# A change to a kernel

A Trainium2 kernel in Tile. Each change is traced through the code before it is run; then its result is given, and at the end why.

## The inputs

From the reference program:

~~~python
D_MODEL = 1024
BATCH = 1
SEQ = 1024
DEPTH = 2
GRID_W = 64
CTX_LEN = 256
N_MIXERS = 2
D_FF = 4 * D_MODEL
CONV_W = 3
ML_HEADS = 8
ML_DV = D_MODEL // ML_HEADS
ML_DQK = ML_DV // 2
ML_QK_COLS = 2 * ML_HEADS * ML_DQK
ML_QKV_COLS = ML_QK_COLS + ML_HEADS * ML_DV
ML_PROJ_COLS = ML_QKV_COLS + ML_HEADS * ML_DV
ML_CHUNK = 128
EPS = 1e-6
N_CONV_LAYERS = (DEPTH + N_MIXERS - 1) // N_MIXERS
N_MLSTM_LAYERS = DEPTH // N_MIXERS
kernel_name = 'hybrid_shortconv_mlstm_dit'
_drawn_inputs = setup_inputs
def setup_inputs(seed: int = 0) -> dict:
    key = jax.random.key(seed)
    ks = jax.random.split(key, 20)
    f32 = jnp.float32
    def nrm(k, shape, fan_in):
        return jax.random.normal(k, shape, f32) * (fan_in ** -0.5)
    x = jax.random.normal(ks[0], (BATCH, SEQ, D_MODEL), f32)
    c = jax.random.normal(ks[1], (BATCH, D_MODEL), f32)
    ctx = jax.random.normal(ks[2], (BATCH, CTX_LEN, D_MODEL), f32)
    c_ctx = jax.random.normal(ks[3], (D_MODEL,), f32)
    norm_w = 1.0 + 0.02 * jax.random.normal(ks[4], (DEPTH, 4, D_MODEL), f32)
    mod_w = nrm(ks[5], (DEPTH, D_MODEL, 6 * D_MODEL), D_MODEL)
    mod_b = 0.01 * jax.random.normal(ks[6], (DEPTH, 6 * D_MODEL), f32)
    mlp_w1 = nrm(ks[7], (DEPTH, D_MODEL, D_FF), D_MODEL)
    mlp_w2 = nrm(ks[8], (DEPTH, D_FF, D_MODEL), D_FF)
    conv_w_in = nrm(ks[9], (N_CONV_LAYERS, D_MODEL, 3 * D_MODEL), D_MODEL)
    conv_w = nrm(ks[10], (N_CONV_LAYERS, CONV_W, D_MODEL), CONV_W)
    conv_w_out = nrm(ks[11], (N_CONV_LAYERS, D_MODEL, D_MODEL), D_MODEL)
    ml_w_qkvo = nrm(ks[12], (N_MLSTM_LAYERS, D_MODEL, ML_PROJ_COLS), D_MODEL)
    ml_w_if = nrm(ks[13], (N_MLSTM_LAYERS, 2, D_MODEL, 2 * ML_HEADS), D_MODEL)
    ig_b = 0.1 * jax.random.normal(ks[14], (N_MLSTM_LAYERS, 2, ML_HEADS), f32)
    fg_b = jnp.linspace(3.0, 6.0, ML_HEADS, dtype=f32) + 0.1 * jax.random.normal(ks[15], (N_MLSTM_LAYERS, 2, ML_HEADS), f32)
    ml_b_if = jnp.concatenate([ig_b, fg_b], axis=-1)
    ml_norm_w = 1.0 + 0.02 * jax.random.normal(ks[16], (N_MLSTM_LAYERS, ML_HEADS * ML_DV), f32)
    ml_w_out = nrm(ks[17], (N_MLSTM_LAYERS, ML_HEADS * ML_DV, D_MODEL), ML_HEADS * ML_DV)
    return {'x': x, 'c': c, 'ctx': ctx, 'c_ctx': c_ctx, 'norm_w': norm_w, 'mod_w': mod_w, 'mod_b': mod_b,
            'mlp_w1': mlp_w1, 'mlp_w2': mlp_w2, 'conv_w_in': conv_w_in, 'conv_w': conv_w,
            'conv_w_out': conv_w_out, 'ml_w_qkvo': ml_w_qkvo, 'ml_w_if': ml_w_if, 'ml_b_if': ml_b_if,
            'ml_norm_w': ml_norm_w, 'ml_w_out': ml_w_out}
def setup_inputs(seed=0):
    import zlib
    import numpy as np
    out = dict(_drawn_inputs(seed))
    spreads = {}
    factors = {}
    for name, (base, spread) in spreads.items():
        noise = np.random.default_rng([zlib.crc32(name.encode()), seed]).standard_normal(out[name].shape)
        drawn = base * np.exp(spread * noise) if base else spread * noise
        out[name] = __import__('jax').numpy.asarray(drawn.astype(out[name].dtype))
    for name, factor in factors.items():
        out[name] = (out[name] * factor).astype(out[name].dtype)
    return out
~~~

## The kernel

This version passes the check below. Parts that the changes do not touch are left out, as marked.

~~~python
from contextlib import ExitStack
import concourse.bass as bass
import concourse.tile as tile
from concourse import mybir
from concourse.masks import make_identity
from concourse._compat import with_exitstack
F32 = mybir.dt.float32
F32R = mybir.dt.float32r
AF = mybir.ActivationFunctionType
ALU = mybir.AluOpType
PSUM = bass.MemoryType.PSUM
P = 128
D = 1024
KD = D // P
CTX = 256
SEQ = 1024
TOK = CTX + SEQ
NT = TOK // P
NCT = CTX // P
DFF = 4096
EPS = 1e-6
HEADS = 8
PASSES = ((0, 0), (0, 1), (1, 0))
C_NORM = 0
C_MODB = 64
C_CONV = 160
C_MLN = 184
C_C = 192
C_GB = 208
N_COLS = 209
@with_exitstack
def hybrid_kernel(
    ctx: ExitStack,
    tc: tile.TileContext,
    x: bass.AP,
# ... lines 36 to 50 left out
):
    nc = tc.nc
    pool = lambda name, **kw: tc.tile_pool(name=name, reuse_waits="tile", **kw)
    cpool = ctx.enter_context(pool("const", bufs=1))
    ident = cpool.tile([P, P], F32, name="ident")
    make_identity(nc, ident)
    cols = cpool.tile([P, N_COLS], F32, name="cols")
    nc.sync.dma_start(cols, cols_in)
    sel = cpool.tile([4, 2], F32, name="sel")
    nc.vector.tensor_add(sel, ident[0:4, 0:4:2], ident[0:4, 1:4:2])
    mhalf = cpool.tile([P, 8], F32, name="mhalf")
    nc.gpsimd.memset(mhalf, -0.5)
    AB = cpool.tile([P, 2, 2, 2, 2, 8], F32, name="AB")
    hold = {}
    def new_hT(es):
        hold["hT"] = es.enter_context(pool("hT", bufs=1, side="right")).tile([P, KD, 2, TOK], F32R, name="hT")
    xd = [tc.dram_tile([TOK, D], F32, name=f"xd{i}") for i in range(3)]
    zd = tc.dram_tile([KD, P, TOK], F32, name="zd")
    gd = tc.dram_tile([HEADS - 2, P, SEQ], F32, name="gd")
# ... lines 70 to 73 left out
    t_d = tc.dram_tile([2, DFF // P // 2, P, 4, 512], F32, name="t_d")
    ad_d = tc.dram_tile([2, HEADS, NT], F32, name="ad_d")
    rawp = ctx.enter_context(pool("raw", bufs=3))
    ringA = ctx.enter_context(pool("ringA", bufs=1))
    small = ctx.enter_context(pool("small", bufs=4))
    acc = ctx.enter_context(pool("acc", bufs=6, space=PSUM))
    tp = ctx.enter_context(pool("tp", bufs=2, space=PSUM))
    NA = 8
    ring = {"n": 0, "slots": []}
    def set_ring(extra=None, n=0, first=0):
        ring["slots"] = [(ringA, i) for i in range(NA)] + [(extra, NA + i) for i in range(n)]
        ring["n"] = first
    def slot(shape):
        pl, i = ring["slots"][ring["n"] % len(ring["slots"])]
        ring["n"] += 1
        return pl.tile(shape, F32R, tag=f"w{i}", name=f"w{i}")
    def split(src, n):
        w = [slot([P, n]) for _ in range(2)]
        nc.scalar.copy(w[0], src)
        nc.vector.tensor_sub(w[1], src, w[0].bitcast(F32))
        return w
    def load_w(src, rp=rawp):
        n = src.shape[-1]
        raw = rp.tile([P, 1024], F32, tag="raw", name="raw")[:, 0:n]
        nc.sync.dma_start(raw, src)
        return split(raw, n)
    def piece(src):
        w = slot([P, 2, 512])
        nc.scalar.copy(w[:, 0], src)
        nc.vector.tensor_sub(w[:, 1], src, w[:, 0].bitcast(F32))
        return w
    def mm_feat(ps, w, t0, n):
        for k in range(KD):
            for i, (a, b) in enumerate(PASSES):
                nc.tensor.matmul(
                    ps,
                    w[a][:, k * P : (k + 1) * P],
                    hold["hT"][:, k, b, t0 : t0 + n],
                    start=(k == 0 and i == 0),
                    stop=(k == KD - 1 and i == 2),
                )
    sig = small.tile([P, 16], F32, tag="sig", name="sig", bufs=1)
    nc.scalar.activation(sig, cols[:, C_C : C_C + 16], AF.Sigmoid)
    sil = cpool.tile([P, 16], F32, name="sil")
    nc.vector.tensor_mul(sil, sig, cols[:, C_C : C_C + 16])
    c4 = cpool.tile([P, KD, 4], F32R, name="c4")
    sil4 = cpool.tile([P, KD, 4], F32, name="sil4")
    nc.gpsimd.memset(sil4, 0.0)
    DIRECT = (0, 1, 2, 3)
# ... lines 123 to 127 left out
    def mod_cols(l, p, src, nv, tp):
        b0 = C_MODB + (l * 6 + p) * 8
        mb = cols[:, b0 : b0 + 8].unsqueeze(1).broadcast_to([P, nv, 8])
        n, kind = divmod(p, 3)
        n0 = C_NORM + (l * 4 + 2 * n + (kind == 2)) * 8
        nw = cols[:, n0 : n0 + 8].unsqueeze(1).broadcast_to([P, nv, 8])
        if kind == 0:
            nc.vector.tensor_add(AB[:, l, n, 1, 0:nv], src, mb)
            return
        cc = small.tile([P, 2, 8], F32, tag="cc", name="cc", bufs=2)
        nc.vector.tensor_add(cc[:, 0:nv], src, mb)
        if kind == 1:
            nc.vector.scalar_tensor_tensor(AB[:, l, n, 0, 0:nv], cc[:, 0:nv], 1.0, nw, ALU.add, ALU.mult)
            return
        g = small.tile([P, 2, 8], F32, tag="cc", name="g", bufs=2)
        nc.vector.tensor_mul(g[:, 0:nv], cc[:, 0:nv], nw)
        pt = tp.tile([P, 512], F32, tag="tp", name="pg")
        nc.tensor.transpose(pt[0 : 8 * nv, 0:P], g[:, 0:nv].rearrange("p v k -> p (v k)"), ident)
        gr = small.tile([16, P], F32, tag="gr", name="gr", bufs=1)
        nc.scalar.copy(gr[0 : 8 * nv], pt[0 : 8 * nv, 0:P])
        nc.sync.dma_start(gate_d[l, n, 0:nv].rearrange("v (k c) -> (v k) c", c=P), gr[0 : 8 * nv])
    def mod_chunk(kk, tp, P0, rps):
        srcs = [mod0[kk, :, h * 1024 : (h + 1) * 1024] for h in range(2)]
        ps = tp.tile([P, 512], F32, tag="tp", name="mod")
        if kk in DIRECT:
            ws = [rps[h].tile([P, 1024], F32, tag="raw", name="raw") for h in range(2)]
            for h in range(2):
                nc.sync.dma_start(ws[h], srcs[h])
            parts = [(sil4[:, k, :], ws[k // 4]) for k in range(KD)]
        else:
            ws = [load_w(srcs[h], rps[h]) for h in range(2)]
            parts = [(c4[:, k, :], ws[k // 4][a]) for k in range(KD) for a in range(2)]
        for i, (cc, w) in enumerate(parts):
            k = i * KD // len(parts)
            nc.tensor.matmul(
                ps[0:4, 0:256],
                cc,
                w[:, (k % 4) * 256 : (k % 4 + 1) * 256],
                start=(i == 0),
                stop=(i == len(parts) - 1),
            )
        row = P0.tile([4, 256], F32, tag="row", name="row")
        nc.scalar.copy(row, ps[0:4, 0:256])
        for p in range(2):
            nc.tensor.matmul(
                ps[:, 256 + 2 * p : 258 + 2 * p], row[:, p * P : (p + 1) * P], sel, start=True, stop=True
            )
        mb = lambda p: cols[:, C_MODB + p * 8 + kk : C_MODB + p * 8 + kk + 1].broadcast_to([P, 2])
        nw = cols[:, C_NORM + kk : C_NORM + kk + 1].broadcast_to([P, 2])
        nc.vector.tensor_add(AB[:, 0, 0, 1, :, kk], ps[:, 256:258], mb(0))
        cc = small.tile([P, 2], F32, tag="cc0", name="cc0", bufs=2)
        nc.vector.tensor_add(cc, ps[:, 258:260], mb(1))
        nc.vector.scalar_tensor_tensor(AB[:, 0, 0, 0, :, kk], cc, 1.0, nw, ALU.add, ALU.mult)
    def mod_dve(l, p, tp, MD):
        nv = 2 if l == 0 or p < 2 else 1
        ac = [MD.tile([P, D], F32, tag=f"macc{v}", name="macc") for v in range(nv)]
        for k in range(KD):
            raw = MD.tile([P, D], F32, tag="mraw", name="mraw", bufs=2)
            nc.sync.dma_start(raw, mod_w[l, k * P : (k + 1) * P, p * D : (p + 1) * D])
            for v in range(nv):
                s = sil[:, v * 8 + k : v * 8 + k + 1]
                if k == 0:
                    nc.vector.tensor_scalar(ac[v], raw, s, None, ALU.mult)
                else:
                    nc.vector.scalar_tensor_tensor(ac[v], raw, s, ac[v], ALU.mult, ALU.add)
        mc = small.tile([P, 2, 8], F32, tag="mc", name="mc", bufs=2)
        def column(v):
            for h in range(2):
                pt = tp.tile([P, 512], F32, tag="tp", name="pm")
                for k in range(4):
                    kk = 4 * h + k
                    nc.tensor.transpose(pt[:, k * P : (k + 1) * P], ac[v][:, kk * P : (kk + 1) * P], ident)
                nc.vector.reduce_sum(
                    mc[:, v, 4 * h : 4 * h + 4], pt.rearrange("p (k c) -> p k c", c=P), axis=mybir.AxisListType.X
                )
            if v == nv - 1:
                mod_cols(l, p, mc[:, 0:nv], nv, tp)
        return [lambda v=v: column(v) for v in range(nv)]
    def rstd_of(ss, n, scale=1.0 / D):
        r = small.tile([P, 8], F32, tag="rstd", name="rstd", bufs=8)
        nc.gpsimd.tensor_scalar(r[:, 0:n], ss, scale, EPS, ALU.mult, ALU.add)
        nc.gpsimd.tensor_tensor(r[:, 0:n], r[:, 0:n], mhalf[:, 0:n], ALU.pow)
        return r
    def unit(xt, xn, jk):
        ss = small.tile([P, 1], F32, tag="ss", name="ss")
        nc.scalar.activation(jk, xt, AF.Square, accum_out=ss)
        r = rstd_of(ss, 1)
        nc.vector.tensor_scalar(xn, xt, r[:, 0:1], None, ALU.mult)
    def pre_norm(xts, xns, junk, t, l, n, T, tp):
        for xt, xn, jk in zip(xts, xns, junk):
            unit(xt, xn, jk)
        nt = len(xts)
        W = nt * P
        per = 512 // W
        v = 1 if t < NCT else 0
        T0 = t * P
        def rest(tp=tp, tag="tp"):
            for k0 in range(0, KD, per):
                pt = tp.tile([P, 512], F32, tag=tag, name="pt")
                val = T.tile([P, per, W], F32, tag="val", name="val")
# ... lines 228 to 241 left out
                nc.vector.tensor_sub(hh[:, :, 1], val, hh[:, :, 0].bitcast(F32))
        return rest
    def post_norm(ys, xsrc, G, T, tt):
        xt = T.tile([P, D], F32, tag="xt", name="xt")
        nc.sync.dma_start(xt, xsrc)
        ss = small.tile([P, 2], F32, tag="ss2", name="ss2")
        for h in range(2):
            nc.scalar.activation(tt[:, h * 512 : (h + 1) * 512], ys[h], AF.Square, accum_out=ss[:, h : h + 1])
        s1 = small.tile([P, 1], F32, tag="ss", name="s1")
        nc.gpsimd.tensor_add(s1, ss[:, 0:1], ss[:, 1:2])
        r = rstd_of(s1, 1)
        for h in range(2):
            sl = slice(h * 512, (h + 1) * 512)
            nc.vector.scalar_tensor_tensor(tt[:, sl], ys[h], r[:, 0:1], G[:, sl], ALU.mult, ALU.mult)
            nc.vector.tensor_add(xt[:, sl], xt[:, sl], tt[:, sl])
        return xt
    class Gates:
        def __init__(self, T, l, n):
            self.T, self.l, self.n, self.v = T, l, n, None
        def __call__(self, t):
            v = 1 if t < NCT else 0
            if v != self.v:
                self.v = v
                self.G = self.T.tile([P, D], F32, tag="G", name="G", bufs=1)
                nc.sync.dma_start(self.G, gate_d[self.l, self.n, v].partition_broadcast(P))
            return self.G
    PIECE = {1: 0, 2: 1, 4: 2, 5: 3, 6: 4, 7: 5, 3: 6}
    def sums(a11, a12, a21, a22, S):
        nc.vector.tensor_add(S[0], a21, a22)
        nc.vector.tensor_sub(S[1], S[0], a11)
        nc.vector.tensor_sub(S[2], a11, a21)
        nc.vector.tensor_sub(S[3], a12, S[1])
    def pre_norm2(xns, t, l, tp):
        v = 1 if t < NCT else 0
        def rest(A, c0, pl, tag, m):
            for k0 in range(0, 4, m):
                val, S = [pl.tile([P, 4, m, P], F32, tag=tag, name=nm, bufs=4 if l and m == 1 else 3) for nm in ("val2", "S2")]
                for kk in range(m):
                    pt = tp.tile([P, 512], F32, tag="tp", name="pt2")
# ... lines 281 to 285 left out
                    for j in range(2):
                        k = k0 + kk + 4 * j
                        nc.scalar.activation(
                            val[:, 1:3, kk] if j else val[:, 0::3, kk],
                            pt[:, j * 256 : (j + 1) * 256].rearrange("p (i c) -> p i c", c=P),
                            AF.Identity,
# ... lines 292 to 295 left out
                for src, i0, n in ((val, 0, 3), (S, 3, 4)):
                    d = A[:, i0 : i0 + n, :, k0 : k0 + m, c0 : c0 + P]
                    nc.scalar.copy(d[:, :, 0], src[:, 0:n])
                    nc.vector.tensor_sub(d[:, :, 1], src[:, 0:n], d[:, :, 0].bitcast(F32))
        return rest
    def out_proj(l, zsrc, held, wsrc, tiles, xsrc, xdst, T, X, Z, acc, tp, G, A, early):
        ws = [load_w(wsrc[k * P : (k + 1) * P, :]) for k in range(KD)]
        later, xns, left = None, [], []
        for t in tiles:
            zs = Z.tile([P, 2, KD, P], F32R, tag="zs", name="zs")
            last = held(t)
            nz = KD - len(last)
            zt = (Z if l else rawp).tile([P, nz * P if l else 1024], F32, tag="zt" if l else "raw", name="zt")
            zt = zt[:, 0 : nz * P].rearrange("p (k c) -> p k c", c=P)
# ... lines 310 to 314 left out
            ps = [acc.tile([P, 512], F32, tag="acc", name=f"op{h}") for h in range(2)]
            for k in range(KD):
                for h in range(2):
                    for i, (a, b) in enumerate(PASSES):
                        nc.tensor.matmul(
                            ps[h],
                            zs[:, a, k, :],
                            ws[k][b][:, h * 512 : (h + 1) * 512],
                            start=(k == 0 and i == 0),
                            stop=(k == KD - 1 and i == 2),
                        )
            if later is not None:
                later()
            tt = X.tile([P, D], F32, tag="xn", name="tt", bufs=4)
            xt = post_norm(ps, xsrc(t), G(t), T, tt)
            nc.sync.dma_start(xdst(t), xt)
            later = None
            ss = small.tile([P, 1], F32, tag="ss", name="ss")
# ... lines 333 to 335 left out
            xns.append(tt)
            if len(xns) == 2:
                i = (t - tiles[0]) // 2
                rest = pre_norm2(xns, t - 1, l, tp)
                xns = []
                if i < early:
                    later = lambda rest=rest, i=i: rest(A, i * P, T, "xt", 2)
                else:
                    left.append(lambda A, rest=rest, i=i: rest(A, (i - early) * P, X, "vs", 1))
        return left
    NQ = DFF // P // 2
    def up_weights(l, q, M=None):
        raw = []
        for j in range(2):
            r = rawp.tile([P, 1024], F32, tag="raw", name="raw")
# ... lines 351 to 353 left out
        if M is None:
            tw = rawp.tile([P, 1024], F32, tag="raw", name="tw0")
            t2, t3 = tw[:, 0:512], tw[:, 512:1024]
        else:
            t2, t3 = [M.tile([P, 512], F32, tag="tw", name="tw", bufs=2) for _ in range(2)]
# ... lines 359 to 368 left out
        w[4] = piece(b21)
        return w
    def up_group(l, q, w, A, n, c0, pl, acc):
        def prod(ps, i, first):
            for k in range(4):
                for j, (a, b) in enumerate(PASSES):
                    nc.tensor.matmul(
                        ps,
                        w[i][:, a, k * P : (k + 1) * P],
                        A[:, PIECE[i], b, k, :],
                        start=(first and k == 0 and j == 0),
                        stop=(k == 3 and j == 2),
                        skip_group_check=not first,
                    )
        bank = lambda nm: acc.tile([P, 512], F32, tag="acc", name=nm)[:, 0:n]
        st = pl.tile([P, 7, n], F32, tag="st7", name="st7", bufs=1)
        r11, r12, r22, c21, u2 = [st[:, i] for i in (0, 1, 2, 5, 6)]
        X, Y, Z, W = bank("psX"), bank("psY"), bank("psZ"), bank("psW")
        add = nc.vector.tensor_add
        prod(X, 1, True)
        nc.scalar.copy(u2, X)
        prod(Y, 6, True)
        add(u2, Y, u2)
        prod(Z, 5, True)
        add(r22, Z, u2)
        prod(W, 7, True)
        add(r22, W, r22)
        prod(X, 2, False)
        prod(Z, 3, False)
        prod(W, 4, False)
        nc.scalar.activation(r11, X, AF.Relu)
        add(r12, Z, u2)
        add(c21, W, u2)
        nc.scalar.activation(r11, r11, AF.Square)
        for c in (r22, r12, c21):
            nc.scalar.activation(c, c, AF.Relu)
            nc.scalar.activation(c, c, AF.Square)
        add(st[:, 3], c21, r22)
        nc.vector.tensor_sub(st[:, 4], st[:, 3], r11)
        nc.vector.tensor_sub(st[:, 5], r11, c21)
        nc.vector.tensor_sub(st[:, 6], r12, st[:, 4])
        nc.sync.dma_start(hid_d[l, :, q, :, c0 : c0 + n].rearrange("s p n -> p s n"), st)
    def down_sums(l, k, M):
        r = []
        for j in range(2):
            r.append(M.tile([P, 1024], F32, tag=f"rw{j}", name="rw", bufs=1))
            nc.sync.dma_start(r[j], w2[l, (2 * k + j) * P : (2 * k + j + 1) * P, :])
        (b11, b12), (b21, b22) = [(x[:, 0:512], x[:, 512:1024]) for x in r]
        t3 = M.tile([P, 512], F32, tag="tw", name="t3", bufs=2)
# ... lines 418 to 424 left out
        nc.sync.dma_start(t_d[l, k, :, 0:2], r[1].rearrange("p (a b) -> p a b", a=2))
    def mlp_up(l, As, sX, left, S1, acc):
        (A0, n0), (A1, n1) = As
        w = up_weights(l, 0)
        up_group(l, 0, w, A0, n0, 0, S1, acc)
        w = up_weights(l, 1)
        for f in left:
            f(A1)
        up_group(l, 1, w, A0, n0, 0, S1, acc)
        sX.close()
        with pool("M", bufs=1, side="right") as M:
            up_group(l, 1, w, A1, n1, n0, M, acc)
            w = up_weights(l, 0, M)
            up_group(l, 0, w, A1, n1, n0, M, acc)
            sums_due = 0
            for q in range(2, NQ):
                w = up_weights(l, q, M)
                for _ in range(2 if q in (6, 10) else 1):
                    down_sums(l, sums_due, M)
                    sums_due += 1
                both = [(A0, n0, 0, S1), (A1, n1, n0, M)]
                for A, n, c0, pl in both if q < NQ - 1 else both[::-1]:
                    up_group(l, q, w, A, n, c0, pl, acc)
    def mlp_down(l, pairs, xsrc, finish, T, H, Y, acc, G):
        NP = len(pairs)
        quarter = lambda nm: Y.tile([P, NP, 512], F32, name=nm)
        p1, u2, u4, c22 = quarter("p1"), quarter("u2"), quarter("u4"), quarter("c22")
        def w_piece(i, k):
            row = lambda j: w2[l, (2 * k + j) * P : (2 * k + j + 1) * P, :]
            src = {1: row(0)[:, 0:512], 2: row(1)[:, 0:512], 3: row(1)[:, 512:1024]}
            r = rawp.tile([P, 1024], F32, tag="raw", name="raw2")[:, 0:512]
            nc.sync.dma_start(r, src[i] if i in src else t_d[l, k, :, {4: 0, 6: 1, 5: 2, 7: 3}[i]])
            return piece(r)
        def h_piece(src, shape):
            n = shape[0] * (shape[1] if len(shape) > 1 else 1)
            r = H.tile([P, NP * P], F32, tag="hr", name="hr", bufs=3)[:, 0:n]
            h = H.tile([P, 2, NP * P], F32R, tag="hp", name="hp", bufs=4)[:, :, 0:n]
            dst = r if len(shape) == 1 else r.rearrange("p (k c) -> p k c", c=P)
            nc.sync.dma_start(dst, src)
            nc.scalar.copy(h[:, 0], r)
            nc.vector.tensor_sub(h[:, 1], r, h[:, 0].bitcast(F32))
            return h
        def mm(ps, h, o, w, first, last):
            for j, (a, b) in enumerate(PASSES):
                nc.tensor.matmul(
                    ps, h[:, a, o : o + P], w[:, b], start=(first and j == 0), stop=(last and j == 2)
                )
        add = nc.vector.tensor_add
        def evict(i, p, ps):
# ... lines 474 to 482 left out
            elif i == 4:
                add(u2[:, p], ps, u2[:, p])
                todo.append(lambda: done(pairs[p][1], [u2[:, p], c22[:, p]]))
            elif i == 2:
                add(p1[:, p], ps, p1[:, p])
            else:
                add(u4[:, p], ps, u4[:, p])
                todo.append(lambda: done(pairs[p][0], [p1[:, p], u4[:, p]]))
        def done(t, ys):
            tt = T.tile([P, D], F32, tag="tmp", name="tt")
            xt = post_norm(ys, xsrc(t), G(t), T, tt)
            nxt = finish(t, xt, tt)
            if nxt is not None:
                rests.append(nxt)
        def step():
            if rests:
                rests.pop(0)()
            elif todo:
                todo.pop(0)()
        todo, rests = [], []
        for i in (1, 6, 5, 7, 4, 2, 3):
            ps = [acc.tile([P, 512], F32, tag="acc", name="psd") for _ in pairs]
            full = NQ // 2 if i == 3 else NQ
            for k in range(full):
                w = w_piece(i, k)
                h = h_piece(hid_d[l, PIECE[i], k, :, 0 : NP * P], [NP * P])
                for p in range(NP):
                    mm(ps[p], h, p * P, w, k == 0, k == NQ - 1)
                if k % 3 != 2:
                    step()
            if full < NQ:
                ws = [w_piece(i, k) for k in range(full, NQ)]
                for p in range(NP):
# ... lines 516 to 521 left out
                    if p:
                        step()
                        step()
            else:
                for p in range(NP):
                    evict(i, p, ps[p])
        while todo:
            todo.pop(0)()
        return rests
    def tok(a):
        return lambda t: a[t * P : (t + 1) * P, :]
    def src0(t):
        return cx[t * P : (t + 1) * P, :] if t < NCT else x[(t - NCT) * P : (t - NCT + 1) * P, :]
    GROUPS = ((0, 256), (256, 512), (768, 512))
    all_tiles = list(range(NT))
    x_tiles = all_tiles[NCT:]
    sT = ExitStack()
    new_hT(sT)
    T = sT.enter_context(pool("T0", bufs=2, side="right"))
    with ExitStack() as s0:
        sB = ExitStack()
        ringB = sB.enter_context(pool("ringB", bufs=1))
        set_ring(ringB, 8)
        zlast = sB.enter_context(pool("zlast", bufs=1)).tile([P, TOK], F32, name="zlast")
        sC = ExitStack()
        C = sC.enter_context(pool("conv", bufs=2))
        def conv_c(psc, n):
            c = C.tile([P, 512], F32, tag="c", name="c")
            nc.scalar.copy(c[:, 0:n], psc[:, 0:n])
            return c
        def conv_y(psu, c, m, t0, n):
            cw = [cols[:, C_CONV + j * 8 + m : C_CONV + j * 8 + m + 1] for j in range(3)]
            u = C.tile([P, 512], F32, tag="u", name="u", bufs=1)
            nc.vector.tensor_mul(u[:, 0:n], psu[:, 0:n], c[:, 0:n])
            y = C.tile([P, 512], F32, tag="y", name="y")
            row = CTX if t0 == 0 else 64
            ur = u[:, 0:n].rearrange("p (r w) -> p r w", w=row)
            yr = y[:, 0:n].rearrange("p (r w) -> p r w", w=row)
            nc.scalar.activation(y[:, 0:n], u[:, 0:n], AF.Identity, scale=cw[1])
            nc.vector.scalar_tensor_tensor(
                yr[:, :, 1:row], ur[:, :, 0 : row - 1], cw[0], yr[:, :, 1:row], ALU.mult, ALU.add
            )
            nc.vector.scalar_tensor_tensor(
                yr[:, :, 0 : row - 1], ur[:, :, 1:row], cw[2], yr[:, :, 0 : row - 1], ALU.mult, ALU.add
            )
            return y
        def conv_z(psb, y, m, t0, n):
            z = zlast[:, t0 : t0 + n] if m == KD - 1 else C.tile([P, 512], F32, tag="z", name="z")[:, 0:n]
            nc.vector.tensor_mul(z, psb[:, 0:n], y[:, 0:n])
            if m < KD - 1:
                nc.sync.dma_start(zd[m, :, t0 : t0 + n], z)
        def conv_mm(w, t0, n, name):
            ps = acc.tile([P, 512], F32, tag="acc", name=name)
            mm_feat(ps[:, 0:n], w, t0, n)
            return ps
        with pool("P0", bufs=2) as P0:
            junk = P0.tile([P, D], mybir.dt.bfloat16, tag="junk", name="junk", bufs=1)
            xt0 = []
            def fetch(tiles):
                for t in tiles:
                    tag, bufs = (("xt", 2), ("xt", 2), ("tmp", 3), ("tmp", 3), ("tmp", 3), ("G", 1))[t % 6]
                    xt = T.tile([P, D], F32, tag=tag, name="xt0", bufs=bufs)
                    nc.sync.dma_start(xt, src0(t))
                    xt0.append(xt)
            def modulated(kk):
                pt = tp.tile([P, 512], F32, tag="tp", name="pt0")
                for t in range(4):
                    nc.tensor.transpose(pt[:, t * P : (t + 1) * P], xt0[t][:, kk * P : (kk + 1) * P], ident)
                val = T.tile([P, 512], F32, tag="val", name="val0")
# ... lines 591 to 602 left out
            ps0 = [[acc.tile([P, 512], F32, tag="acc", name=f"ps0{g}{i}") for i in range(3)] for g in range(2)]
            def conv_k(k):
                for g in range(2):
                    for j in range(3):
                        for i, (a, b) in enumerate(PASSES):
                            nc.tensor.matmul(
                                ps0[g][j][:, 0:256],
                                ws[j][a][:, k * P : (k + 1) * P],
                                hold["hT"][:, k, b, g * 256 : (g + 1) * 256],
                                start=(k == 0 and i == 0),
                                stop=(k == KD - 1 and i == 2),
                            )
            slots = ring["slots"]
            for kk in range(KD):
                ring["slots"] = slots[6:]
                mod_chunk(kk, tp, P0, (rawp, P0))
                if kk < 2:
                    fetch((2 * kk, 2 * kk + 1))
# ... lines 621 to 642 left out
            for g in range(2):
                c = conv_c(ps0[g][0], 256)
                y = conv_y(ps0[g][1], c, 0, g * 256, 256)
                conv_z(ps0[g][2], y, 0, g * 256, 256)
            for t in range(4, NT, 2):
                if t > 4:
                    fetch((t, t + 1))
                pre_norm(xt0[t : t + 2], xt0[t : t + 2], [junk, junk], t, 0, 0, T, tp)()
                c = conv_c(conv_mm(ws[0], t * P, 256, "psc"), 256)
                y = conv_y(conv_mm(ws[1], t * P, 256, "psu"), c, 0, t * P, 256)
                conv_z(conv_mm(ws[2], t * P, 256, "psb"), y, 0, t * P, 256)
        with pool("MD", bufs=1) as MD:
            mods = [(0, 2), (1, 2), (0, 3), (1, 3), (0, 4), (1, 4), (0, 5), (1, 5), (1, 0), (1, 1)]
            state = {"slot": 0, "due": 2, "done": []}
            def tick():
                if state["slot"] >= state["due"]:
                    if state["done"]:
                        state["done"].pop(0)()
                    if mods and not state["done"]:
                        state["due"] += 4 if mods[0][0] == 1 and mods[0][1] > 1 else 7
                        state["done"] = mod_dve(*mods.pop(0), tp, MD)
                state["slot"] += 1
            for m in range(1, KD):
                ws = [load_w(cin[part * KD + m]) for part in (1, 2, 0)]
                for t0, n in GROUPS:
                    c = conv_c(conv_mm(ws[0], t0, n, "psc"), n)
                    tick()
                    y = conv_y(conv_mm(ws[1], t0, n, "psu"), c, m, t0, n)
                    tick()
                    conv_z(conv_mm(ws[2], t0, n, "psb"), y, m, t0, n)
                    tick()
        sT.close()
        sC.close()
        sA = ExitStack()
        A0 = sA.enter_context(pool("A0", bufs=1, side="right")).tile([P, 7, 2, 4, 384], F32R, name="A0")
        sX, sT = ExitStack(), ExitStack()
        X = sX.enter_context(pool("X", bufs=2, side="right"))
        T = sT.enter_context(pool("T", bufs=3, side="right"))
        with pool("Z", bufs=2) as Z:
            left = out_proj(
                0, lambda t: zd[0 : KD - 1, :, t * P : (t + 1) * P].rearrange("k p t -> p k t"),
                lambda t: [zlast[:, t * P : (t + 1) * P]], cout,
                all_tiles, src0, tok(xd[0]), T, X, Z, acc, tp, Gates(T, 0, 0), A0, 3,
            )
        sB.close()
        sT.close()
        set_ring()
        with pool("S1", bufs=1) as S1, pool("A1", bufs=1) as pA1:
            A1 = pA1.tile([P, 7, 2, 4, 256], F32R, name="A1")
            mlp_up(0, ((A0, 384), (A1, 256)), sX, left, S1, acc)
        sA.close()
    sH, sT = ExitStack(), ExitStack()
    new_hT(sH)
    T = sT.enter_context(pool("T1", bufs=2, side="right"))
    with pool("Y", bufs=1) as Y, pool("H", bufs=1) as H:
        def finish(t, xt, tt):
            if t >= NCT:
                nc.sync.dma_start(tok(xd[1])(t), xt)
            return pre_norm([xt], [tt], [tt], t, 1, 0, T, tp)
        pend = mlp_down(
            0, [(t, t + 1) for t in range(0, NT, 2)], tok(xd[0]), finish, T, H, Y, acc, Gates(T, 0, 1)
        )
    set_ring(None, 0, 4)
    PG = ((0, 256), (256, 384), (640, 384), (1024, 256))
    R = 40
    HP = 1500
    f0, f1 = slice(0, 8), slice(32, 40)
    ch = lambda t: t.rearrange("r (c s) -> r c s", s=P)
    sG = ExitStack()
    sgp = sG.enter_context(pool("sg", bufs=2))
    with ExitStack() as s1:
        K1 = s1.enter_context(pool("K1", bufs=1))
        pr = s1.enter_context(pool("pair", bufs=2))
        acol = K1.tile([P, 8, 2, 8], F32, name="acol")
        wkcol = K1.tile([P, NT, 2, 8], F32, name="wkcol")
        flcol = K1.tile([P, 8, 2, 8], F32, name="flcol")
        adb = K1.tile([P, HEADS, NT], F32, name="adb")
        mask = K1.tile([P, 2, P], F32, name="mask")
        lower, upper = slice(0, 64), slice(64, P)
        qz = K1.tile([P, 2, SEQ], F32, name="qz")
# ... lines 723 to 725 left out
        NEG = -1e30
        nc.gpsimd.affine_select(mask[:, 0], mask[:, 0], pattern=[[1, P]], compare_op=ALU.is_ge, fill=NEG, base=0, channel_multiplier=-1)
        nc.gpsimd.affine_select(mask[:, 1], mask[:, 1], pattern=[[-1, P]], compare_op=ALU.is_ge, fill=NEG, base=0, channel_multiplier=1)
        zall = pr.tile([P, TOK], F32, tag="V", name="zall")
        gcol = pr.tile([P, NT, 4, 32], F32, tag="kT", name="gcol")
        nc.gpsimd.memset(gcol, 0.0)
        GP = 288
        def gate_rows():
            for i in range(0, NT, 4):
                n = min(4, NT - i)
                pt = acc.tile([P, 512], F32, tag="acc", name="ptz")
                for t in range(i, i + n):
                    nc.tensor.transpose(
                        pt[:, (t - i) * P : (t - i + 1) * P], gcol[:, t].rearrange("p g c -> p (g c)"), ident
                    )
                nc.scalar.activation(
                    zall[:, i * P : (i + n) * P], pt[:, 0 : n * P], AF.Identity, bias=cols[:, C_GB : C_GB + 1]
                )
        class Pair:
            def __init__(self, j):
                self.j = j
                self.kT = pr.tile([P, TOK], F32, tag="kT", name="kT")
                self.V = pr.tile([P, NT, 2, 129], F32, tag="V", name="V")
                nc.gpsimd.memset(self.V[:, :, :, 128:129], 1.0)
                self.g, self.per = (GP, 3) if j == 0 else (256, 4)
                with tc.high_priority(offset=HP if j == 0 else 0):
                    self.w = load_w(wk[j])
                    n = self.per * self.g
                    src = wvg if j == 0 else wv[j - 1]
                    self.wv = [load_w(src[:, i : min(i + n, KD * self.g)]) for i in range(0, KD * self.g, n)]
            def k(self, groups, ps_pool=tp, tag="tp"):
                for t0, n in groups:
                    ps = ps_pool.tile([P, 512], F32, tag=tag, name="psk")
                    mm_feat(ps[:, 0:n], self.w, t0, n)
                    nc.scalar.copy(self.kT[:, t0 : t0 + n], ps[:, 0:n])
            def v(self, tiles):
                for t in tiles:
                    ps = tp.tile([P, 512], F32, tag="tp", name="psv")
                    for k in range(KD):
                        for i, (a_, b_) in enumerate(PASSES):
                            nc.tensor.matmul(
                                ps[:, 0 : self.g],
                                hold["hT"][:, k, a_, t * P : (t + 1) * P],
                                self.wv[k // self.per][b_][:, k % self.per * self.g : (k % self.per + 1) * self.g],
                                start=(k == 0 and i == 0),
                                stop=(k == KD - 1 and i == 2),
                            )
                    nc.scalar.copy(self.V[:, t, :, 0:128], ps[:, 0:256].rearrange("p (h v) -> p h v", h=2))
                    if self.g > 256:
                        nc.scalar.copy(gcol[:, t, :, 0:8], ps[:, 256:GP].rearrange("p (g c) -> p g c", g=4))
            def q(self, groups):
                w = load_w(wq[self.j])
                for t0, n in groups:
                    ps = tp.tile([P, 512], F32, tag="tp", name="psq")
                    mm_feat(ps[:, 0:n], w, t0, n)
                    for hh, r in enumerate((lower, upper)):
                        nc.scalar.activation(
                            qz[r, hh, t0 - CTX : t0 - CTX + n], ps[r, 0:n], AF.Identity, scale=0.125
                        )
        XG = ((256, 512), (768, 512))
        pair = Pair(0)
        pair.k(PG[0:2], acc, "acc")
        pair.v([0, 1, 2, 3, 4, 5, 7, 9])
        for f in pend:
            f(acc, "acc")
        pair.v([6, 8])
        gate_rows()
        pair.k(PG[2:])
        sT.close()
        with pool("gates", bufs=1, side="right") as gp:
            lf = gp.tile([R, TOK], F32, name="lf")
            nc.sync.dma_start(lf, zall[64 : 64 + R])
            l1 = gp.tile([R, TOK], F32, name="l1")
# ... lines 799 to 802 left out
            msk = gp.tile([R, TOK], F32, name="msk")
# ... lines 804 to 806 left out
            b = gp.tile([R, TOK], F32, name="b")
            m = gp.tile([R, TOK], F32, name="m")
# ... lines 809 to 819 left out
            a = gp.tile([R, TOK], F32, name="a")
            nc.vector.tensor_sub(a, zall[0:R], b)
            M_ = gp.tile([R, TOK], F32, name="M_")
            nc.vector.tensor_sub(M_, m, b)
            ml = gp.tile([R, NT], F32, name="ml")
            mp = gp.tile([R, NT], F32, name="mp")
            ad = gp.tile([R, NT], F32, name="ad")
            adst = gp.tile([R, NT], F32, name="adst")
# ... lines 828 to 858 left out
            for src, dst, c0 in ((wkr, wkcol, 0), (a, acol, NCT), (m, flcol, NCT)):
                pt = acc.tile([P, 512], F32, tag="acc", name="ptg")
                for c in range(c0, NT):
                    nc.tensor.transpose(
                        pt[:, (c - c0) * R : (c - c0 + 1) * R], src[:, c * P : (c + 1) * P], ident[0:R, 0:R]
                    )
                pv = pt[:, 0 : (NT - c0) * R].rearrange("p (c r) -> p c r", r=R)
                for d in range(2):
                    nc.vector.tensor_copy(dst[:, :, d], pv[:, :, 32 * d : 32 * d + 8])
        hp = s1.enter_context(pool("head", bufs=2, side="right"))
        sts = [hp.tile([P, NT, 2, 129], F32, name=f"st{i}", bufs=1) for i in range(2)]
        for t in sts:
            nc.gpsimd.memset(t[upper, :, 0], 0.0)
            nc.gpsimd.memset(t[lower, :, 1], 0.0)
        def states(pair):
            j = pair.j
            for c in range(NT):
                pk = acc.tile([P, 512], F32, tag="acc", name="pk")
                nc.tensor.transpose(pk[:, 0:P], pair.kT[:, c * P : (c + 1) * P], ident)
                kk = hp.tile([P, 2, 2, 64], F32, tag="kk", name="kk")
                for hh in range(2):
# ... lines 880 to 883 left out
                    )
                sb = 1 - c if c < NCT else NT + 1 - c
                for hh in range(2):
                    o = 128 + hh * 129
# ... lines 888 to 893 left out
            for hh in range(2):
                h = 2 * j + hh
                for s_ in range(1, NT - 1):
                    nc.vector.scalar_tensor_tensor(
                        sts[hh][:, s_], sts[hh][:, s_ - 1], adb[:, h, s_ : s_ + 1], sts[hh][:, s_], ALU.mult, ALU.add
                    )
        def attend(pair, hh):
            h = 2 * pair.j + hh
            kT, V, st = pair.kT, pair.V, sts[hh]
            qw = hp.tile([P, SEQ], F32, tag="qw", name="qw")
# ... lines 904 to 906 left out
            if pair.j < HEADS // 2 - 1:
                hb = hp.tile([P, 8, P], F32, tag="hb", name="hb")
            else:
                hb = pr.tile([P, 8, P], F32, tag="V" if hh else "kT", name="hb")
            ssq = small.tile([P, 8], F32, tag="ssq", name="ssq", bufs=4)
            Dm = {}
            def front(c):
                if c % 2 == 0:
                    D2 = hp.tile([P, 2, 2 * P], F32, tag="Dm", name="Dm")
# ... lines 916 to 924 left out
                po = acc.tile([P, 512], F32, tag="acc", name="po")
                g = c + NCT
                nc.tensor.matmul(
                    po[:, 0:P], kT[:, g * P : (g + 1) * P], qz[:, hh, c * P : (c + 1) * P], start=True, stop=True
                )
                pm = hp.tile([P, 2, P], F32, tag="pm", name="pm")
                nc.vector.tensor_mul(pm, po[:, 0:P].unsqueeze(1).broadcast_to([P, 2, P]), Dc)
                return po, pm
            def back(c, po, pm):
                g = c + NCT
                o = po[:, 128:386].rearrange("p (d v) -> p d v", d=2)
                steps = (g - 1, NT - g)
                for d in range(2):
                    nc.tensor.matmul(o[:, d], pm[:, d], V[:, g, hh], start=True, stop=False)
# ... lines 939 to 941 left out
                dn = small.tile([P, 2], F32, tag="dn", name="dn")
# ... lines 943 to 945 left out
                h1 = hp.tile([P, P], F32, tag="h1", name="h1")
# ... lines 947 to 955 left out
            def out_gate():
# ... lines 957 to 962 left out
                sg = sgp.tile([P, SEQ], F32, tag="sg", name="sg")
                for t0, n in XG:
                    ps = tp.tile([P, 512], F32, tag="tp", name="pso")
                    mm_feat(ps, w, t0, n)
                    nc.scalar.activation(sg[:, t0 - CTX : t0 - CTX + n], ps, AF.Sigmoid)
                return sg
            def read_out(sg):
                for i in range(2):
                    pt = acc.tile([P, 512], F32, tag="acc", name="pth")
                    for c in range(4):
                        nc.tensor.transpose(pt[:, c * P : (c + 1) * P], hb[:, 4 * i + c], ident)
                    sl = slice(i * 512, (i + 1) * 512)
                    nc.vector.scalar_tensor_tensor(
                        sg[:, sl], pt, cols[:, C_MLN + h : C_MLN + h + 1], sg[:, sl], ALU.mult, ALU.mult
                    )
                if h < HEADS - 2:
                    nc.sync.dma_start(gd[h], sg)
            return out_gate, read_out
        fin = []
        for j in range(HEADS // 2):
            if j:
                pair = nxt if j == 1 else Pair(j)
                if j > 1:
                    pair.k(GROUPS)
# ... lines 987 to 1000 left out
    sH.close()
    sA, sX, sT = ExitStack(), ExitStack(), ExitStack()
    A0 = sA.enter_context(pool("A2", bufs=1, side="right")).tile([P, 7, 2, 4, 256], F32R, name="A2")
    X = sX.enter_context(pool("X2", bufs=2, side="right"))
    T = sT.enter_context(pool("T2", bufs=3, side="right"))
    with pool("Z2", bufs=2) as Z, pool("ringB2", bufs=1) as ringB:
        set_ring(ringB, 8)
        left = out_proj(
            1, lambda t: gd[0 : KD - 2, :, (t - NCT) * P : (t - NCT + 1) * P].rearrange("k p t -> p k t"),
            lambda t: [sg[:, (t - NCT) * P : (t - NCT + 1) * P] for sg in sgs], wmo,
            x_tiles, tok(xd[1]), tok(xd[2]), T, X, Z, acc, tp, Gates(T, 1, 0), A0, 2,
        )
    sG.close()
    sT.close()
    set_ring()
    with pool("S3", bufs=1) as S1, pool("A3", bufs=1) as pA1:
        A1 = pA1.tile([P, 7, 2, 4, 256], F32R, name="A3")
        mlp_up(1, ((A0, 256), (A1, 256)), sX, left, S1, acc)
    sA.close()
    with pool("T3", bufs=2, side="right") as T, pool("Y2", bufs=1) as Y, pool("H2", bufs=1) as H:
        def finish2(t, xt, tt):
            for h in range(2):
                sl = slice(h * 512, (h + 1) * 512)
                nc.sync.dma_start(out[(t - NCT) * P : (t - NCT + 1) * P, sl], xt[:, sl])
        mlp_down(
            1, [(t, t + 1) for t in range(NCT, NT, 2)], tok(xd[2]), finish2, T, H, Y, acc, Gates(T, 1, 1)
        )
def lay_out(inputs):
    import numpy as np
    f = lambda n: np.asarray(inputs[n])
    kc = lambda a: a.reshape(-1, P).T
    feat = lambda w, n: np.ascontiguousarray(
        w.reshape(KD, P, -1, n).transpose(2, 1, 0, 3).reshape(-1, P, KD * n)
    )
    gb = np.zeros((P, 1), np.float32)
    wif, bif = f("ml_w_if")[0], f("ml_b_if")[0]
    gates = wif.reshape(2, KD, P, 2, 8).transpose(2, 1, 3, 0, 4).reshape(P, KD, 32)
    for r in range(2):
        for part in range(2):
            o = part * 64 + r * 32
            gb[o : o + 8, 0] = bif[r][part * 8 : part * 8 + 8]
    cols = np.concatenate(
        [
            kc(f("norm_w")), kc(f("mod_b")), kc(f("conv_w")[0]), kc(f("ml_norm_w")[0]),
            kc(f("c")[0]), kc(f("c_ctx")), gb,
        ],
        axis=1,
    )
    qkvo = f("ml_w_qkvo")[0]
    wv = qkvo[:, 1024:2048].reshape(KD, P, 4, 256).transpose(2, 1, 0, 3)
    mod0 = np.ascontiguousarray(
        f("mod_w")[0][:, : 2 * D].reshape(KD, P, 2, KD, P).transpose(3, 1, 0, 2, 4).reshape(KD, P, 2 * D)
    )
    return {
        "x": f("x")[0],
        "cx": f("ctx")[0],
        "cols_in": np.ascontiguousarray(cols),
        "mod0": mod0,
        "mod_w": f("mod_w"),
        "cin": feat(f("conv_w_in")[0], P),
        "cout": f("conv_w_out")[0],
        "w1": np.stack([feat(f("mlp_w1")[l], P) for l in range(2)]),
        "w2": f("mlp_w2"),
        "wq": feat(qkvo[:, 0:512], P),
        "wk": feat(qkvo[:, 512:1024], P),
        "wv": np.ascontiguousarray(wv[1:].reshape(3, P, KD * 256)),
        "wo": feat(qkvo[:, 2048:3072], P),
        "wvg": np.ascontiguousarray(np.concatenate([wv[0], gates], axis=2).reshape(P, KD * 288)),
        "wmo": f("ml_w_out")[0],
    }
def kernel(**inputs):
    import numpy as _np
    import concourse.bacc as _bacc
    import concourse.tile as _tile
    from concourse import mybir as _mybir
    from concourse.bass_utils import run_bass_kernel_spmd as _run
    nc = _bacc.Bacc("TRN2", target_bir_lowering=False, num_devices=1, dynamic_dma_scratch_size=1024)
    arrays, args = {}, {}
    for name, a in lay_out(inputs).items():
        a = _np.ascontiguousarray(a)
        arrays[f"in_{name}_dram"] = a
        args[name] = nc.dram_tensor(f"in_{name}_dram", a.shape, _mybir.dt.from_np(a.dtype), kind="ExternalInput").ap()
    out = nc.dram_tensor("out_0_dram", (SEQ, D), F32, kind="ExternalOutput").ap()
    with _tile.TileContext(nc) as tc:
        hybrid_kernel(tc, *args.values(), out)
    r = _run(nc, [arrays], core_ids=[0])
    return r.results[0]["out_0_dram"].reshape(1, SEQ, D)
~~~

## The check

Each version is built for the chip and then run in the instruction-level simulator with its race detector on. The run must end, and the outputs must be finite and agree with the reference within bounds. A version can fail by a data race, a semaphore race, a deadlock, NaN or inf, wrong values, a read of memory that it has not written, or a refusal by the build. The simulator fills memory that was never written with NaN and refuses most reads of bytes that still belong to an earlier tile. Tile gives a tile its slot at its first write; tiles of one tag take their slots in the order in which the code first writes them, while other ready work may be reordered; a deadlock over slots is found when the kernel is built.

## Change 1, to the kernel above

~~~diff
--- before.py
+++ after.py
@@ -181,7 +181,7 @@
     def mod_dve(l, p, tp, MD):
         nv = 2 if l == 0 or p < 2 else 1
         ac = [MD.tile([P, D], F32, tag=f"macc{v}", name="macc") for v in range(nv)]
-        for k in range(KD):
+        def rows(k):
             raw = MD.tile([P, D], F32, tag="mraw", name="mraw", bufs=2)
             nc.sync.dma_start(raw, mod_w[l, k * P : (k + 1) * P, p * D : (p + 1) * D])
             for v in range(nv):
@@ -202,7 +202,7 @@
                 )
             if v == nv - 1:
                 mod_cols(l, p, mc[:, 0:nv], nv, tp)
-        return [lambda v=v: column(v) for v in range(nv)]
+        return [lambda k=k: rows(k) for k in range(KD)], [lambda v=v: column(v) for v in range(nv)]
     def rstd_of(ss, n, scale=1.0 / D):
         r = small.tile([P, 8], F32, tag="rstd", name="rstd", bufs=8)
         nc.gpsimd.tensor_scalar(r[:, 0:n], ss, scale, EPS, ALU.mult, ALU.add)
@@ -445,7 +445,7 @@
                 both = [(A0, n0, 0, S1), (A1, n1, n0, M)]
                 for A, n, c0, pl in both if q < NQ - 1 else both[::-1]:
                     up_group(l, q, w, A, n, c0, pl, acc)
-    def mlp_down(l, pairs, xsrc, finish, T, H, Y, acc, G):
+    def mlp_down(l, pairs, xsrc, finish, T, H, Y, acc, G, side=()):
         NP = len(pairs)
         quarter = lambda nm: Y.tile([P, NP, 512], F32, name=nm)
         p1, u2, u4, c22 = quarter("p1"), quarter("u2"), quarter("u4"), quarter("c22")
@@ -499,7 +499,7 @@
                 rests.pop(0)()
             elif todo:
                 todo.pop(0)()
-        todo, rests = [], []
+        todo, rests = list(side), []
         for i in (1, 6, 5, 7, 4, 2, 3):
             ps = [acc.tile([P, 512], F32, tag="acc", name="psd") for _ in pairs]
             full = NQ // 2 if i == 3 else NQ
@@ -652,15 +652,17 @@
                 y = conv_y(conv_mm(ws[1], t * P, 256, "psu"), c, 0, t * P, 256)
                 conv_z(conv_mm(ws[2], t * P, 256, "psb"), y, 0, t * P, 256)
         with pool("MD", bufs=1) as MD:
-            mods = [(0, 2), (1, 2), (0, 3), (1, 3), (0, 4), (1, 4), (0, 5), (1, 5), (1, 0), (1, 1)]
+            mods = [(0, 2), (1, 2), (0, 3), (1, 3), (0, 4), (1, 4), (0, 5), (1, 0), (1, 1)]
             state = {"slot": 0, "due": 2, "done": []}
             def tick():
                 if state["slot"] >= state["due"]:
                     if state["done"]:
                         state["done"].pop(0)()
                     if mods and not state["done"]:
-                        state["due"] += 4 if mods[0][0] == 1 and mods[0][1] > 1 else 7
-                        state["done"] = mod_dve(*mods.pop(0), tp, MD)
+                        state["due"] += 4 if mods[0][0] == 1 and mods[0][1] > 1 else 8
+                        rows, state["done"] = mod_dve(*mods.pop(0), tp, MD)
+                        for f in rows:
+                            f()
                 state["slot"] += 1
             for m in range(1, KD):
                 ws = [load_w(cin[part * KD + m]) for part in (1, 2, 0)]
@@ -1017,13 +1019,19 @@
         A1 = pA1.tile([P, 7, 2, 4, 256], F32R, name="A3")
         mlp_up(1, ((A0, 256), (A1, 256)), sX, left, S1, acc)
     sA.close()
-    with pool("T3", bufs=2, side="right") as T, pool("Y2", bufs=1) as Y, pool("H2", bufs=1) as H:
+    with ExitStack() as s2:
+        MD = s2.enter_context(pool("MD2", bufs=1, side="right"))
+        T = s2.enter_context(pool("T3", bufs=2, side="right"))
+        Y = s2.enter_context(pool("Y2", bufs=1))
+        H = s2.enter_context(pool("H2", bufs=1))
+        rows, columns = mod_dve(1, 5, tp, MD)
         def finish2(t, xt, tt):
             for h in range(2):
                 sl = slice(h * 512, (h + 1) * 512)
                 nc.sync.dma_start(out[(t - NCT) * P : (t - NCT + 1) * P, sl], xt[:, sl])
         mlp_down(
-            1, [(t, t + 1) for t in range(NCT, NT, 2)], tok(xd[2]), finish2, T, H, Y, acc, Gates(T, 1, 1)
+            1, [(t, t + 1) for t in range(NCT, NT, 2)], tok(xd[2]), finish2, T, H, Y, acc, Gates(T, 1, 1),
+            rows + columns,
         )
 def lay_out(inputs):
     import numpy as np
~~~

### Trace

1. The hunks, in the diff's order.
   - `mod_dve`: the k loop becomes `def rows(k)`. It touches tags `macc{v}` and `mraw` (bufs 2), the `mod_w` loads and the VectorE accumulation.
   - The return value becomes a pair: 8 row closures and nv column closures.
   - `mlp_down` gets `side=()`, and `todo` starts as `list(side)`.
   - In the first MD section, (1, 5) leaves `mods`, the larger step of `due` goes from 7 to 8, and `tick` runs the rows at once.
   - In the last section, pool `MD2` opens on the right. `mod_dve(1, 5, tp, MD)` is called there, and `rows + columns` goes to `mlp_down`.

2. Names and closures. `rows` binds `ac`, `MD` and `nv` from its own call, and `lambda k=k` fixes k. `ac[v]` is first written in rows(0) by `tensor_scalar(ac[v], raw, s, None, ALU.mult)`. Rows 1 to 7 then read and write it. In `tick`, the local `rows` is a list and every closure runs before `slot` advances, so the instruction sequence of one call equals the old loop. The tile `mc` is still taken from `small` with bufs 2 and is written in `column`. The restructuring itself closes.

3. Where does (1, 5) put its result, and who reads it? `divmod(5, 3)` gives n=1, kind=2, so `mod_cols` ends in a DMA to `gate_d[1, 1, 0:nv]`. For l=1 and p=5, nv is 1, so only v=0 is written. The readers are `Gates(T, 1, 1)` with t from 2 to 9, thus v=0, through `gate_d[self.l, self.n, v]`. The written index is the one read.

4. Is that write traced before the read? `side` holds 8 rows and one column, 9 entries, at the head of `todo`. During i=1 the k loop has 16 trips and calls `step()` when k % 3 != 2. The k values that skip are 2, 5, 8, 11 and 14, so 11 steps run. `rests` is empty, so entries 0 to 8 are popped in order. The first `done` is appended at i == 4 and calls `G(t)` later still. Tile then orders the DRAM read after the DRAM write. The gate row is ready.

5. Resources of the late work. MD2 needs macc0 at 4096 B and mraw at 2 x 4096 B, 12288 B per partition. The layer-0 `mlp_down` runs beside `hT`, which is 8*2*1280*4 = 81920 B and absent here, with a larger Y and H. Space is not in question. The column uses two `tp` banks in turn and `finish2` returns None, so no `rests` compete for them. `sil`, `cols` and `ident` sit in `const` and stay live. On the right MD2 lies under T3, and the stack unwinds in reverse order.

6. Operands in the moved work. `tensor_scalar` and `scalar_tensor_tensor` take SBUF tensors and a [P, 1] scalar on VectorE, all starting at partition 0. The transposes write PSUM from TensorE. `reduce_sum` reads one PSUM tensor into SBUF. The Trainium skill's PSUM page allows VectorE one PSUM tensor input, and there is one here.

7. Does the new pacing still finish `mods`? The ticks number 7 values of m (1 to 7), times 3 groups, times 3 calls: 63, so `slot` is 0 to 62 at the tests. `due` starts at 2. Nine jobs are left: (0,2), (1,2), (0,3), (1,3), (0,4), (1,4), (0,5), (1,0), (1,1).
   - Slot 2: start (0,2), due 10, two columns pending.
   - Slot 10: column 0. Slot 11: column 1, start (1,2), due 14, one column pending.
   - Slot 14: its column, start (0,3), due 22.
   - Slots 22 and 23: both columns, start (1,3), due 26.
   - Slot 26: its column, start (0,4), due 34.
   - Slots 34 and 35: both columns, start (1,4), due 38.
   - Slot 38: its column, start (0,5), due 46.
   - Slots 46 and 47: both columns, start (1,0). Here p=0 is not > 1, so due becomes 54, and nv is 2.
   - Slots 54 and 55: both columns, start (1,1), due 62, nv is 2.
   - Slot 62: column 0 of (1,1). This is the last tick.

8. Cross-check by sum: 2 + 8+4+8+4+8+4+8+8+8 = 62 for the first column of (1,1), so column 1 would need slot 63. In the passing code the sum is 2 + 7+4+7+4+7+4+7+4+7+7 = 60, with columns at 60 and 61, both inside 0 to 62. The old pacing fits with one tick to spare, while the new one is short by one.

9. Does anything drain `state["done"]` afterwards? After the m loop the printed text goes straight to `sT.close()` and `sC.close()`, with no omitted lines between. `state` is used nowhere else. The closure for v=1 of (1,1) is dropped.

10. What does the dropped closure carry? `if v == nv - 1: mod_cols(l, p, mc[:, 0:nv], nv, tp)` holds only for v=1. So `mod_cols(1, 1, ...)` never runs for either variant. Its kind is 1 and its write is `scalar_tensor_tensor(AB[:, l, n, 0, 0:nv], ...)`, so `AB[:, 1, 0, 0, 0:2]` stays unwritten. The other printed writers of AB are kind 0, (0, 0, ...) in `mod_chunk`, and kind 1 for (0,4) and (1,4), which fill n=1. None covers l=1, n=0, index 0. The omitted lines 123 to 127 stand by the `sil4` and `c4` setup; no printed line shows an initial fill of AB.

11. Who reads those bytes? The `finish` of the layer-0 `mlp_down` calls `pre_norm([xt], [tt], [tt], t, 1, 0, T, tp)`, whose `rest` applies the layer-1 modulation to build `hT`. Its AB lines (228 to 241) are left out, but this call's arguments l=1, n=0 name the slice, and `AB[..., 0]` holds (1 + scale) times the norm weight, which the modulation needs. `AB` is in `const` with bufs 1, so nothing earlier filled the bytes, and the simulator holds NaN there.

12. Weighing. The late gate job is ordered and fits. The pacing fault is certain on every schedule, because the Python trace never emits the write. The first consequence is a read of the never-written layer-1 scale in `AB`, before any output is compared. The same fault could also surface as NaN in the modulated activations, since the unwritten bytes are NaN; the read comes first. The forecast is a failure by a read of memory that was never written.

Verdict before the run: it reads memory that it has not written, or goes out of bounds (chance of passing: 3 in 100).

### Result

The version read memory that it had not written, or went out of bounds.

~~~text
RuntimeError: Attempt to read data for sbuf tensor AB_69 (id: 10) accessed memory that's uninitialized
~~~

## Trying a fix

Steps 7 to 11 found this. The uninitialized tensor in the message, `AB_69` (id 10), is `AB`; its missing writer is the v=1 column of (1,1), due at slot 63 while ticks end at 62. Draining `state["done"]` supplies it without undoing the step of 8.

~~~diff
--- before.py
+++ after.py
@@ -674,4 +674,6 @@
                     conv_z(conv_mm(ws[2], t0, n, "psb"), y, m, t0, n)
                     tick()
+            for f in state["done"]:
+                f()
         sT.close()
         sC.close()
~~~

After slot 62 `mods` is empty and one closure remains, so the drain emits the (1,1) column and its `mod_cols` inside pool `MD`, while `macc1` is live. It takes two more `tp` tiles in turn and no new pool. The failing version already built and ran, so space and slots look settled. The late (1,5) job has not yet been reached in the simulator; its nine entries precede every `G(t)`, which leaves a small risk. Chance of passing: 92 in 100.

The patched version passed the check.

The patched version passes the check, which bears out that the missing column write was the fault; it was not run on a chip. The patch cures it, because the drain emits the closure that writes the scale. The step of 8 and the late (1, 5) work stay. The last column is now traced after the last `conv_z`. `mlp_down` already drains its list with `while todo`.

## Why change 1 failed

The deciding rule comes from the code: a closure left in a list emits nothing, so Tile has no write to order before the read. Before the change the step of 7 protected these lines, with the last columns at slots 60 and 61, inside the 63 ticks. A chip would meet the fault too, since the scale would be whatever bytes SBUF held (not run).

The trace in hindsight. Step 7 decided it by running the pacing to slot 62. Step 8 confirmed it by the two sums, and steps 9 and 10 followed the dropped closure to the missing write; these deciding steps hold. Step 11 rested on left-out lines for the exact `AB` read, and step 10 noted that lines 123 to 127 are unseen; the message settles only that some of `AB` was read unwritten. The patched version keeps the late (1, 5) work of steps 3 to 6 unchanged and passes, which settles its gate order in the simulator only.

To carry over. When deferred closures are popped by a fixed number of ticks and a change alters the job list, the step or the number of ticks, rerun the counter to the last tick and check that every closure is still called or drained.
